# A change to a kernel

A Trainium2 kernel in raw Bass. Each change is traced through the code before it is run; then its result is given, and at the end why.

## The inputs

From the reference program:

~~~python
D_MODEL = 1024
BATCH = 1
SEQ = 256
DEPTH = 1
DEC_BATCH = 1
DEC_SEQ = 1024
PAST_LEN = 512
GRID_W = 64
HEAD_DIM = 64
ATTN_SCALE = HEAD_DIM ** -0.5
EPS = 1e-6
NA_HEADS = 8
NA_WIDTH = NA_HEADS * HEAD_DIM
NA_KH = 8
NA_KW = 16
NA_QCB = 16
NA_KCB = 32
NA_NCB = GRID_W // NA_QCB
WA_Q_HEADS = 8
WA_KV_HEADS = 2
WA_GROUP = WA_Q_HEADS // WA_KV_HEADS
WA_WIDTH = WA_Q_HEADS * HEAD_DIM
WA_KV_WIDTH = WA_KV_HEADS * HEAD_DIM
WINDOW = 128
WA_BLOCK = 128
ROPE_HALF = HEAD_DIM // 2
ROPE_BASE = 10000.0
IN_SPLITS = (NA_WIDTH, NA_WIDTH, NA_WIDTH, NA_WIDTH,
             WA_WIDTH, WA_KV_WIDTH, WA_KV_WIDTH, WA_WIDTH,
             D_MODEL, D_MODEL)
D_IN = 4 * NA_WIDTH + 2 * WA_WIDTH + 2 * WA_KV_WIDTH + 2 * D_MODEL
kernel_name = "hybrid_natten_swa_diffusion_step"
_drawn_inputs = setup_inputs
def setup_inputs(seed: int = 0) -> dict:
    key = jax.random.key(seed)
    ks = jax.random.split(key, 20)
    f32 = jnp.float32
    nrm = lambda k, shp, s: jax.random.normal(k, shp, f32) * s
    return {
        "x_prompt": nrm(ks[0], (BATCH, SEQ, D_MODEL), 1.0),
        "x_sample": nrm(ks[1], (DEC_BATCH, DEC_SEQ, D_MODEL), 1.0),
        "cache_a_k": nrm(ks[2], (DEC_BATCH, DEPTH, PAST_LEN, NA_HEADS, HEAD_DIM), 1.0),
        "cache_a_v": nrm(ks[3], (DEC_BATCH, DEPTH, PAST_LEN, NA_HEADS, HEAD_DIM), 1.0),
        "cache_b_k": nrm(ks[4], (DEC_BATCH, DEPTH, PAST_LEN, WA_KV_HEADS, HEAD_DIM), 1.0),
        "cache_b_v": nrm(ks[5], (DEC_BATCH, DEPTH, PAST_LEN, WA_KV_HEADS, HEAD_DIM), 1.0),
        "c": nrm(ks[6], (DEC_BATCH, D_MODEL), 1.0),
        "c_ctx": nrm(ks[7], (D_MODEL,), 1.0),
        "w_ada": nrm(ks[8], (DEPTH, D_MODEL, 3 * D_MODEL), D_MODEL ** -0.5),
        "b_ada": nrm(ks[9], (DEPTH, 3 * D_MODEL), 0.02),
        "w_in": nrm(ks[10], (DEPTH, D_MODEL, D_IN), D_MODEL ** -0.5),
        "rpb_a": nrm(ks[11], (DEPTH, NA_HEADS, 2 * NA_KH - 1, 2 * NA_KW - 1), 0.1),
        "sink_b": nrm(ks[12], (DEPTH, WA_Q_HEADS), 0.5),
        "w_br_a": nrm(ks[13], (DEPTH, NA_WIDTH, D_MODEL), NA_WIDTH ** -0.5),
        "w_br_b": nrm(ks[14], (DEPTH, WA_WIDTH, D_MODEL), WA_WIDTH ** -0.5),
        "w_out": nrm(ks[15], (DEPTH, D_MODEL, D_MODEL), D_MODEL ** -0.5),
        "final_norm_g": 1.0 + nrm(ks[16], (D_MODEL,), 0.02),
    }
def setup_inputs(seed=0):
    import zlib
    import numpy as np
    out = dict(_drawn_inputs(seed))
    spreads = {}
    factors = {'cache_a_k': 3.364,
     'cache_a_v': 3.015,
     'cache_b_k': 3.808,
     'cache_b_v': 3.406,
     'rpb_a': 64.0,
     'sink_b': 28.856,
     'final_norm_g': 8.197}
    for name, (base, spread) in spreads.items():
        noise = np.random.default_rng([zlib.crc32(name.encode()), seed]).standard_normal(out[name].shape)
        drawn = base * np.exp(spread * noise) if base else spread * noise
        out[name] = __import__('jax').numpy.asarray(drawn.astype(out[name].dtype))
    for name, factor in factors.items():
        out[name] = (out[name] * factor).astype(out[name].dtype)
    return out
~~~

## The kernel

This version passes the check below. Parts that the changes do not touch are left out, as marked.

~~~python
from contextlib import ExitStack
import numpy as np
import concourse.bass as bass
from concourse import mybir
F32 = mybir.dt.float32
F32R = mybir.dt.float32r
ALU = mybir.AluOpType
ACT = mybir.ActivationFunctionType
AX = mybir.AxisListType
P = 128
D = 1024
KD = D // P
LAT, PROMPT = 1024, 256
TOK = LAT + PROMPT
PAST = 512
HD = 64
# ... lines 17 to 19 left out
QR, QC = 8, 16
KR, KC = 12, 32
# ... lines 22 to 28 left out
NB = KR * KC
SW = PAST + NB
PAIRS = 4
EPS = 1e-6
QSCALE = -(HD ** -0.5)
BIG = 1e30
VH = 10
UNIT = 320
UNITS = TOK // UNIT
GROUPS = [(0, 512), (512, 512), (1024, 256)]
# ... lines 39 to 44 left out
def split_mm(eng, out, lhs, rhs, n_k, begun=None):
    for k in range(n_k):
        for i, (a, b) in enumerate(((0, 0), (0, 1), (1, 0))):
            mm = eng.matmul(out, lhs(a, k), rhs(b, k), start=(k == 0 and i == 0), stop=(k == n_k - 1 and i == 2))
            if begun is not None and k == 0 and i == 0:
                mm.then_inc(begun, 1)
    return mm
def split(eng, hi, lo, src, one, hi_sem, hi_value, lo_sem):
    eng.tensor_tensor(hi, src, one[:, :].to_broadcast(list(src.shape)), ALU.mult).then_inc(hi_sem, 1)
    eng.wait_ge(hi_sem, hi_value)
    eng.tensor_tensor(lo, src, hi.bitcast(F32), ALU.subtract).then_inc(lo_sem, 1)
def startup(nc, io, hm, ident, wv, wkb):
    with ExitStack() as ctx:
        def sb(name, shape, dt=F32):
            return ctx.enter_context(nc.sbuf_tensor(name, shape, dt))
        def ps(name, shape):
            return ctx.enter_context(nc.psum_tensor(name, shape, F32))
# ... lines 62 to 73 stand in the diff
        modc = sb("modc", [P, 2 * KD, 2])
        modf = sb("modf", [P, 2 * KD, 2])
        ss = sb("ss", [P, 12])
        rms = sb("rms", [P, 12])
        rstd = sb("rstd", [P, 12])
        epsc = sb("epsc", [P, 1])
        one = sb("one", [P, 1])
        mod_ps = ps("mod_ps", [P, 4, 512])
        t_ps = ps("t_ps", [P, 2, 512])
        junk = ps("junk", [P, D])
        small_in, ident_in, kraw_in, eps_set = sem("small_in"), sem("ident_in"), sem("kraw_in"), sem("eps_set")
# ... lines 85 to 87 left out
        silu_done, wada_used, mod_row, mod_t, mod_c, mod_ready = (
            sem(n) for n in ("silu_done", "wada_used", "mod_row", "mod_t", "mod_c", "mod_ready"))
        sq_done, rms_done, rstd_done, xn_done, xt_done = (
            sem(n) for n in ("sq_done", "rms_done", "rstd_done", "xn_done", "xt_done"))
        h_done, hi_done, lo_done, v_hi, v_lo, k_hi, k_lo = (
# ... lines 93 to 105 stand in the diff
                    sp.wait_ge(wada_used, i - 3)
                k, half = i // 2, i % 2
                sp.dma_start(wada[:, i % 4, :], io["w_ada"][k * P:(k + 1) * P, half * D:(half + 1) * D]
# ... lines 109 to 126 stand in the diff
            pool.memset(one[:, :], 1.0).then_inc(eps_set, 1)
            pool.wait_ge(eps_set, 2)
            for k in range(KD):
# ... lines 130 to 136 stand in the diff
            act.activation(scol[:, :, :], ccol[:, :, :], ACT.Silu).then_inc(silu_done, 1)
            act.wait_ge(eps_set, 1)
            def norms(g):
                t0, n = XG[g]
                act.wait_ge(x_in[g], 16)
# ... lines 142 to 148 stand in the diff
                               ).then_inc(rms_done, 1)
            norms(0)
            norms(1)
            act.wait_ge(mod_ready, 1)
            for i, (g, k) in enumerate(chunks):
# ... lines 154 to 156 left out
                act.wait_ge(xt_done, i + 1)
# ... lines 158 to 163 left out
        def _(pe):
            pe.wait_ge(silu_done, 1)
            for i in range(2 * KD):
                k, half = i // 2, i % 2
                pe.wait_ge(wada_in[i % 4], 16 * (i // 4 + 1))
                for c in range(2):
                    mm = pe.matmul(mod_ps[0:2, 2 * half + c, :], scol[:, k, :], wada[:, i % 4, c * 512:(c + 1) * 512],
                                   start=(k == 0), stop=(k == KD - 1))
                mm.then_inc(wada_used, 1)
# ... lines 173 to 186 stand in the diff
            def normalise(g):
                t0, n = XG[g]
                dve.wait_ge(rms_done, g + 1)
# ... lines 190 to 201 stand in the diff
                dve.tensor_tensor(modc[:, :, s], mod_ps[:, 0, 0:4 * KD].rearrange("p (b s) -> p b s", s=2)[:, :, s],
                                  bcol[:, :], ALU.add).then_inc(mod_c, 1)
# ... lines 204 to 206 left out
            for i, (g, k) in enumerate(chunks):
                if i == KD + 2:
                    normalise(2)
                t0, n = XG[g][0] * P, XG[g][1] * P
                dve.wait_ge(h_done, i + 1)
                dve.tensor_copy(hm[:, 0, k, t0:t0 + n], h32[:, i % 2, 0:n]).then_inc(hi_done, 1)
                dve.wait_ge(hi_done, i + 1)
# ... lines 214 to 220 stand in the diff
        def ps(name, shape):
            return ctx.enter_context(nc.psum_tensor(name, shape, F32))
        def sem(name):
            return nc.alloc_semaphore(name=name)
# ... lines 225 to 228 left out
        cos, sin = sb("cos_v", [P, LAT]), sb("sin_v", [P, LAT])
        raw, swp, rot = sb("raw_v", [P, 512]), sb("swp_v", [P, 512]), sb("rot_v", [P, 512])
        wgate = sb("wgate", [P, 2, D])
        gcc, gsc = sb("gcc", [P, KD, 2]), sb("gsc", [P, KD, 2])
# ... lines 233 to 238 stand in the diff
        mm_done, v_hi, v_lo, v_copy = sem("v_mm"), sem("v_hi2"), sem("v_lo2"), sem("v_copy")
        v_out = [sem(f"v_out{i}") for i in range(2)]
        vo_out = sem("vo_out")
        k_raw, k_swp, k_cos, k_sin, k_rot, k_hi, k_lo, k_copy, k_out = (
            sem(n) for n in ("k_raw", "k_swp", "k_cos", "k_sin", "k_rot", "kv_hi", "kv_lo", "k_copy", "k_out"))
        block = ctx.enter_context(nc.Block())
# ... lines 245 to 248 left out
        def _(sp):
            sp.dma_start(gcc[:, :, :], io["c_col"]).then_inc(small_in, 16)
            sp.dma_start(gb[:, :], io["b_gate"].to_broadcast([2, D])).then_inc(small_in, 16)
            sp.dma_start(cos[:, :], io["cos"]).then_inc(table_in, 16)
            sp.dma_start(sin[:, :], io["sin"]).then_inc(table_in, 16)
            def load_gate_weights(k):
# ... lines 255 to 260 stand in the diff
                             ).then_inc(v_out[t % 2], 16)
# ... lines 262 to 305 left out
        def _(act):
            act.wait_ge(small_in, 32)
            act.activation(gsc[:, :, :], gcc[:, :, :], ACT.Silu).then_inc(silu_done, 1)
            for u in range(NU):
# ... lines 310 to 316 left out
                act.activation(vst[:, t % 2, 5 * n:5 * n + 5, 0:HD],
                               v_ps[:, u % 4, 0:HW].rearrange("p (h c) -> p h c", c=HD), ACT.Copy).then_inc(v_hi, 1)
            for g, (t0, n) in enumerate(GROUPS):
                act.wait_ge(mm_done, NU + g + 1)
                if g == 1:
                    act.wait_ge(k_lo, 1)
                if g == 2:
                    act.wait_ge(k_lo, 2)
# ... lines 325 to 330 stand in the diff
                pool.tensor_tensor(swp[:, :], swp[:, :], sin[:, t0:t0 + n], ALU.mult).then_inc(k_sin, 1)
        @block.vector
        def _(dve):
            for u in range(NU):
# ... lines 335 to 337 left out
                dve.tensor_tensor(vst[:, t % 2, 5 * n:5 * n + 5, HD:],
                                  v_ps[:, u % 4, 0:HW].rearrange("p (h c) -> p h c", c=HD), hi.bitcast(F32),
                                  ALU.subtract).then_inc(v_lo, 1)
            dve.wait_ge(table_in, 32)
            for g, (t0, n) in enumerate(GROUPS):
                dve.wait_ge(k_raw, g + 1)
                if g < 2:
                    dve.tensor_tensor(rot[:, :], raw[:, :], cos[:, t0:t0 + n], ALU.mult).then_inc(k_cos, 1)
                    dve.stream_shuffle(swp[:, :], raw[:, :], SWAP16).then_inc(k_swp, 1)
                    dve.wait_ge(k_sin, g + 1)
                    dve.wait_ge(k_cos, g + 1)
                    dve.tensor_tensor(rot[:, :], rot[:, :], swp[:, :], ALU.add).then_inc(k_rot, 1)
                    dve.wait_ge(k_rot, g + 1)
                else:
                    dve.tensor_copy(kout[:, :], rot[:, 0:n]).then_inc(k_copy, 1)
                dve.tensor_copy(kst[:, 0, t0:t0 + n], rot[:, 0:n]).then_inc(k_hi, 1)
                dve.wait_ge(k_hi, g + 1)
                dve.tensor_tensor(kst[:, 1, t0:t0 + n], rot[:, 0:n], kst[:, 0, t0:t0 + n].bitcast(F32), ALU.subtract
                                  ).then_inc(k_lo, 1)
            dve.wait_ge(small_in, 32)
# ... lines 358 to 364 stand in the diff
            return ctx.enter_context(nc.sbuf_tensor(f"{name}_{branch}", shape, dt))
        def ps(name, shape):
# ... lines 367 to 375 stand in the diff
        kc = sb("kc", [P, 2, PAST], F32R)
        CH = 2 if A else 1
        vc = sb("vc", [P, PAST // P, CH, 2 * HD], F32R)
        vw = sb("vw", [P, 16 if A else 8, CH * 2 * HD], F32R)
        vp = sb("vp", [P, 2, CH * 2 * HD], F32R)
        pr = sb("pr", [P, 2, NB + PAST + NB])
        pt = sb("pt", [P, 2, 14 * P], F32R)
# ... lines 383 to 389 stand in the diff
        den = sb("den", [P, 2])
        rden = sb("rden", [P, 2])
        if A:
            rb = sb("rb", [P, BR, BC])
            comb = sb("comb", [P, 2, 2, NB])
            rowm = sb("rowm", [P, 2, KR])
            colm = sb("colm", [P, 3, KC])
            kout = sb("kout", [P, PROMPT])
        else:
            band = sb("band", [P, 3, NB])
            cos, sin = sb("cos", [P, LAT]), sb("sin", [P, LAT])
            raw, swp, rot = sb("raw", [P, 512]), sb("swp", [P, 512]), sb("rot", [P, 512])
            sink = sb("sink", [P, 8])
# ... lines 403 to 406 left out
        s_ps = ps("s_ps", [P, 4, 512])
        t_ps = ps("t_ps", [P, 2, 512])
        o_ps = ps("o_ps", [P, 512])
# ... lines 410 to 424 stand in the diff
        ckh, cvh = sem("ckh"), sem("cvh")
        proj_done, xa, xd, x_used = sem("proj_done"), sem("xa"), sem("xd"), sem("x_used")
# ... lines 427 to 435 left out
        r_raw, r_swp, r_cos, r_sin, r_rot = (sem(n) for n in ("r_raw", "r_swp", "r_cos", "r_sin", "r_rot"))
        nsk_done, ones_set = sem("nsk_done"), sem("ones_set")
        block = ctx.enter_context(nc.Block())
        base = 0 if A else PAIRS
# ... lines 440 to 455 left out
        def chunk_blocks(s):
            if s < 2:
                return [[(0, 0), (0, 1), (1, 0), (1, 1)]]
            if A:
# ... lines 460 to 462 left out
            ctx_ = [(kb, t) for kb in range(4) for t in (0, 1)]
# ... lines 464 to 488 stand in the diff
                    load_tile(1)
                sp.wait_ge(pvb_done, p * (STEPS - 2))
                if A:
# ... lines 492 to 500 left out
                else:
# ... lines 502 to 506 left out
                    for h in range(2):
                        for part in range(2):
                            r0 = HD * ((h + part) % 2)
                            sp.dma_start(kk[r0:r0 + HD, h, :].bitcast(F32), io["kb_d"][kv, part]).then_inc(kk_in, 16)
                if A:
                    sp.wait_ge(comb_done, p * 12)
# ... lines 513 to 541 stand in the diff
                        pool.wait_ge(rb_in, (p * 2 + h + 1) * 16)
                    if n >= 2:
                        pool.wait_ge(m_done, p * 2 * STEPS + 4 + [2, 6, 8, 10][n - 2])
                    for t in range(2):
                        b = rb[:, (4 if t == 0 else 0):(4 if t == 0 else 0) + KR, TYPE_OFF[ty] + 16:TYPE_OFF[ty] + 16 + KC]
                        c = comb[:, n % 2, t, :].rearrange("p (r c) -> p r c", c=KC)
                        rm = rowm[:, t, :].rearrange("p (r o) -> p r o", o=1).to_broadcast([P, KR, KC])
                        cm = colm[:, ty:ty + 1, :].to_broadcast([P, KR, KC])
# ... lines 550 to 558 stand in the diff
                    split_tile(2)
                    split_tile(3)
                    bias(0, 2)
# ... lines 562 to 593 stand in the diff
                    if s < 2:
                        h, cols = s, lambda ap: ap[..., LAT + t * P:LAT + (t + 1) * P]
                    elif A:
# ... lines 597 to 599 left out
                    r0 = HD * h
                    pe.matmul(out, cols(q1[:, h, :]), rhs(h, slice(0, P)), start=True, stop=False)
# ... lines 602 to 612 stand in the diff
                            mm = score(s, t, s_ps[:, 2 * t, 0:PROMPT], lambda h, r: kk[r, h, LAT:TOK])
                            continue
                        score(s, t, s_ps[:, 2 * t + s % 2, :], lambda h, r: kc[r, h, :])
                        if A:
                            j = (s - 2) % 4
                            mm = score(s, t, near_bank(s, t),
                                       lambda h, r: grid(kk[r, h, :], 4 * t, KR, KC0[j], KC))
                        else:
                            w0 = min(max(s - 3, 0), 5) * P
                            mm = score(s, t, near_bank(s, t), lambda h, r: kk[r, h, w0:w0 + NB])
                    mm.then_inc(s_done, 1)
# ... lines 624 to 672 left out
                unit(STEPS + 1)
# ... lines 674 to 704 stand in the diff
                if A:
# ... lines 706 to 770 left out
        def _(dve):
            if not A:
                dve.wait_ge(const_in, 64)
                dve.tensor_scalar(nsink[:, :], sink[:, :], -1.0, None, ALU.mult).then_inc(nsk_done, 1)
                dve.wait_ge(nsk_done, 1)
            with dve.Fori(0, PAIRS) as p:
                if not A:
                    dve.tensor_copy(nsk[:, :], nsink[:, bass.ds(p * 2, 2)]).then_inc(nsk_done, 1)
# ... lines 779 to 793 stand in the diff
                        dve.tensor_copy(tiled(q1[HD:P, 1, tok]), rows(bank[HD:P, :])).then_inc(xd, 1)
                        dve.wait_ge(xa, p * 9 + 2 * n + 1)
                        dve.tensor_copy(tiled(q1[HD:P, 0, tok]), rows(bank[0:HD, :])).then_inc(xd, 1)
                        dve.tensor_tensor(tiled(q2[0:HD, tok]), rows(bank[0:HD, :]), tiled(q1[0:HD, 0, tok]).bitcast(F32),
                                          ALU.subtract)
                        dve.wait_ge(xa, p * 9 + 2 * n + 2)
                        dve.wait_ge(xd, p * 9 + 2 * n + 1)
# ... lines 801 to 824 stand in the diff
                        dve.wait_ge(xd, p * 6 + 2 * n + 2)
                        for h in range(2):
                            r = slice(h * HD, (h + 1) * HD)
                            last = dve.tensor_tensor(q2[r, tok], rot[r, 0:tn], q1[r, h, tok].bitcast(F32), ALU.subtract)
                        last.then_inc(x_used, 1)
# ... lines 830 to 918 left out
def finish(nc, io):
    with ExitStack() as ctx:
        def sb(name, shape, dt=F32):
            return ctx.enter_context(nc.sbuf_tensor(f"{name}_f", shape, dt))
        def sem(name):
            return nc.alloc_semaphore(name=f"{name}_f")
        CT = 256
# ... lines 926 to 937 left out
        ss, rms, rstd = sb("ss", [P, 2]), sb("rms", [P, 2]), sb("rstd", [P, 2])
        epsc = sb("eps", [P, 1])
        b_ps = ctx.enter_context(nc.psum_tensor("b_ps", [P, 2, 2, 512], F32))
        y_ps = ctx.enter_context(nc.psum_tensor("y_ps", [P, 2, D], F32))
        w_in = [sem(f"w_in{s}") for s in range(4)]
        w_hi, w_lo_dve, w_lo_pool = sem("w_hi"), sem("w_lo_dve"), sem("w_lo_pool")
# ... lines 944 to 1136 left out
        def _(dve):
# ... lines 1138 to 1156 left out
            def body(i, first, last):
# ... lines 1158 to 1175 left out
                for e in range(2):
# ... lines 1177 to 1179 left out
                    for n in range(2):
                        half = slice(n * 512, (n + 1) * 512)
                        dve.wait_ge(y_mm, i * 4 + 2 * e + n + 1)
                        dve.tensor_tensor(y[:, e, half], y_ps[:, e, half], gate[:, half], ALU.mult).then_inc(gated, 1)
# ... lines 1184 to 1186 left out
                    dve.reciprocal(rstd[:, e:e + 1], rms[:, e:e + 1]).then_inc(r_done, 1)
                    dve.wait_ge(r_done, i * 2 + e + 1)
                    dve.scalar_tensor_tensor(out=y[:, e, :], in0=y[:, e, :], scalar=rstd[:, e:e + 1], in1=gain[:, :],
                                             op0=ALU.mult, op1=ALU.mult).then_inc(y_done, 1)
            turns(dve, body)
def build(nc, io):
    before = nc.snapshot_sems()
# ... lines 1194 to 1208 stand in the diff
    qr, qc = np.arange(P) // QC, np.arange(P) % QC
    row = np.zeros((P, 2, KR), np.float32)
    for t in range(2):
        r, kr = QR * t + qr[:, None], 4 * t + np.arange(KR)[None]
        start = np.clip(r - NA_KH // 2, 0, ROWS - NA_KH)
        row[:, t] = np.where((kr >= start) & (kr < start + NA_KH), 0.0, BIG)
    col = np.zeros((P, 3, KC), np.float32)
    for ty, j in enumerate(TYPE_BLOCK):
        q, kc = j * QC + qc[:, None], KC0[j] + np.arange(KC)[None]
        start = np.clip(q - NA_KW // 2, 0, GRID_W - NA_KW)
        col[:, ty] = np.where((kc >= start) & (kc < start + NA_KW), 0.0, BIG)
    band = np.zeros((P, 3, NB), np.float32)
# ... lines 1221 to 1228 left out
    cos, sin = np.cos(ang).astype(np.float32), np.sin(ang).astype(np.float32)
    c["cos"] = np.tile(np.concatenate([cos, cos], 1).reshape(HD, LAT), (2, 1))
    c["sin"] = np.tile(np.concatenate([-sin, sin], 1).reshape(HD, LAT), (2, 1))
    c["rowmask"], c["colmask"], c["band"] = row, col, band
    return c
def layout(x_prompt, x_sample, cache_a_k, cache_a_v, cache_b_k, cache_b_v, c, c_ctx, w_ada, b_ada, w_in, rpb_a,
           sink_b, w_br_a, w_br_b, w_out, final_norm_g):
    f = lambda a: np.asarray(a)
    a = constants()
    a["x"] = np.concatenate([f(x_sample)[0], f(x_prompt)[0]])
    a["c_col"] = np.stack([f(c)[0], f(c_ctx)], -1).reshape(KD, P, 2).transpose(1, 0, 2)
    a["b_col"] = f(b_ada)[0, :2 * D].reshape(2 * KD, P).T
# ... lines 1241 to 1247 stand in the diff
    a["w_br"] = np.concatenate([f(w)[0].reshape(4, P, KD, P).transpose(2, 1, 0, 3) for w in (w_br_a, w_br_b)], 2
                               ).reshape(KD, P, D)
    a["w_out"] = f(w_out)[0].reshape(KD, P, D).transpose(1, 0, 2)
    a["cka"] = f(cache_a_k)[0, 0].transpose(1, 2, 0).reshape(PAIRS, P, PAST)
# ... lines 1252 to 1266 left out
def kernel(**inputs):
# ... lines 1268 to 1271 left out
    io = {}
    for name, a in arrays.items():
        io[name[3:]] = nc.dram_tensor(name, list(a.shape), mybir.dt.from_np(a.dtype), kind="ExternalInput").ap()
    for name, shape in SCRATCH.items():
        io[name] = nc.dram_tensor(name, shape, F32, kind="Internal").ap()
    for name, shape in OUTS.items():
        io[name] = nc.dram_tensor(name, shape, F32, kind="ExternalOutput").ap()
# ... lines 1279 to 1285 left out
~~~

## The check

Each version is built for the chip and then run in the instruction-level simulator with its race detector on. The run must end, and the outputs must be finite and agree with the reference within bounds. A version can fail by a data race, a semaphore race, a deadlock, NaN or inf, wrong values, a read of memory that it has not written, or a refusal by the build. The simulator fills memory that was never written with NaN and refuses most reads of bytes that still belong to an earlier tile. The race detector takes semaphore waits and drains, with what follows from them, as order. Queue order serves between TensorE's matmuls and transposes, except in the row-tile case below; on another engine it does not order a compute instruction's write after an earlier compute instruction's read, whatever the distance. It also counts as data races, when nothing orders them, two engines on one PSUM bank and 32-partition quadrant, reads included; two matmuls from different row tiles of one tiling mode into one bank and quadrant; and two Pool instructions in which different Q7 cores both read or both write the same 16 partitions, the cores being counted from each operand's start partition. A wait on an engine's compute instruction covers its earlier compute instructions. Most reads of SBUF or PSUM bytes last written under another tensor's name are refused, padding included.

## Change 1, to the kernel above

~~~diff
--- before.py
+++ after.py
@@ -62,12 +62,12 @@
         def sem(name):
             return nc.alloc_semaphore(name=name)
         XG = [(0, 4), (4, 4), (8, 2)]
-        x = sb("x", [P, 2, 4, D])
+        x4, x2 = sb("x4", [P, 2, 4, D]), sb("x2", [P, 2, D])
         wada = sb("wada", [P, 4, D])
         vraw = sb("vraw", [P, 2, VH * HD])
-        kraw = sb("kraw", [P, D])
         h32 = sb("h32", [P, 2, 512])
-        modrow = sb("modrow", [2, 2 * D])
+        modrow = wada[0:2, 0:2, :].rearrange("p a b -> p (a b)")
+        kraw = wada[:, 3, :]
         ccol = sb("ccol", [P, KD, 2])
         scol = sb("scol", [P, KD, 2])
         bcol = sb("bcol", [P, 2 * KD])
@@ -93,13 +93,13 @@
             sem(n) for n in ("h_done", "hi_done", "lo_done", "v_hi", "v_lo", "k_hi", "k_lo"))
         block = ctx.enter_context(nc.Block())
         chunks = [(g, k) for g in range(3) for k in range(KD)]
+        def x(g):
+            return x4[:, g, :, :] if g < 2 else x2
         @block.sync
         def _(sp):
             def load_x(g):
                 t0, n = XG[g]
-                if g == 2:
-                    sp.wait_ge(xt_done, KD)
-                sp.dma_start(x[:, g % 2, 0:n, :], io["x"][t0 * P:(t0 + n) * P, :].rearrange("(t p) d -> p t d", p=P)
+                sp.dma_start(x(g)[:, :, :], io["x"][t0 * P:(t0 + n) * P, :].rearrange("(t p) d -> p t d", p=P)
                              ).then_inc(x_in[g], 16)
             def load_wada(i):
                 if i >= 4:
@@ -109,18 +109,20 @@
                              ).then_inc(wada_in[i % 4], 16)
             sp.dma_start(ccol[:, :, :], io["c_col"]).then_inc(small_in, 16)
             sp.dma_start(bcol[:, :], io["b_col"]).then_inc(small_in, 16)
-            sp.dma_start(ident[:, :], io["ident"]).then_inc(ident_in, 16)
-            load_x(0)
             for i in range(2 * KD):
                 load_wada(i)
-                if i == 7:
-                    load_x(1)
+                if i == KD:
+                    load_x(0)
+            sp.dma_start(ident[:, :], io["ident"]).then_inc(ident_in, 16)
+            load_x(1)
             for k in range(KD):
                 if k >= 2:
                     sp.wait_ge(v_lo, k - 1)
                 sp.dma_start(vraw[:, k % 2, :], io["w_v"][:, k, :]).then_inc(vraw_in[k % 2], 16)
-            sp.dma_start(kraw[:, :], io["w_kb"]).then_inc(kraw_in, 16)
-            load_x(2)
+                if k == 2:
+                    load_x(2)
+            sp.wait_ge(wada_used, 2 * KD)
+            sp.dma_start(kraw, io["w_kb"]).then_inc(kraw_in, 16)
         @block.gpsimd
         def _(pool):
             pool.memset(epsc[:, :], EPS).then_inc(eps_set, 1)
@@ -130,7 +132,7 @@
                 pool.wait_ge(vraw_in[k % 2], 16 * (k // 2 + 1))
                 split(pool, wv[:, 0, k, :], wv[:, 1, k, :], vraw[:, k % 2, :], one, v_hi, k + 1, v_lo)
             pool.wait_ge(kraw_in, 16)
-            split(pool, wkb[:, 0, :], wkb[:, 1, :], kraw[:, :], one, k_hi, 1, k_lo)
+            split(pool, wkb[:, 0, :], wkb[:, 1, :], kraw, one, k_hi, 1, k_lo)
         @block.scalar
         def _(act):
             act.wait_ge(small_in, 32)
@@ -142,7 +144,7 @@
                 for t in range(n):
                     if t0 + t > 0:
                         act.wait_ge(sq_done, t0 + t)
-                    act.activation(junk[:, :], x[:, g % 2, t, :], ACT.Square, accum_out=ss[:, t0 + t:t0 + t + 1]
+                    act.activation(junk[:, :], x(g)[:, t, :], ACT.Square, accum_out=ss[:, t0 + t:t0 + t + 1]
                                    ).then_inc(sq_done, 1)
                 act.wait_ge(sq_done, t0 + n)
                 act.activation(rms[:, t0:t0 + n], ss[:, t0:t0 + n], ACT.Sqrt, bias=epsc[:, 0:1], scale=1.0 / D
@@ -173,14 +175,14 @@
             pe.wait_ge(ident_in, 16)
             pe.wait_ge(mod_row, 1)
             for b in range(2 * KD):
-                mm = pe.transpose(mod_ps[:, 0, 2 * b:2 * b + 2], modrow[0:2, b * P:(b + 1) * P], ident[0:2, 0:2])
+                mm = pe.transpose(mod_ps[:, 0, 2 * b:2 * b + 2], modrow[:, b * P:(b + 1) * P], ident[0:2, 0:2])
             mm.then_inc(mod_t, 1)
             for i, (g, k) in enumerate(chunks):
                 pe.wait_ge(xn_done, XG[g][0] + XG[g][1])
                 if i >= 2:
                     pe.wait_ge(h_done, i - 1)
                 for t in range(XG[g][1]):
-                    mm = pe.transpose(t_ps[:, i % 2, t * P:(t + 1) * P], x[:, g % 2, t, k * P:(k + 1) * P], ident[:, :])
+                    mm = pe.transpose(t_ps[:, i % 2, t * P:(t + 1) * P], x(g)[:, t, k * P:(k + 1) * P], ident[:, :])
                 mm.then_inc(xt_done, 1)
         @block.vector
         def _(dve):
@@ -190,12 +192,12 @@
                 dve.reciprocal(rstd[:, t0:t0 + n], rms[:, t0:t0 + n]).then_inc(rstd_done, 1)
                 dve.wait_ge(rstd_done, g + 1)
                 for t in range(n):
-                    dve.tensor_scalar(x[:, g % 2, t, :], x[:, g % 2, t, :], rstd[:, t0 + t:t0 + t + 1], None, ALU.mult
+                    dve.tensor_scalar(x(g)[:, t, :], x(g)[:, t, :], rstd[:, t0 + t:t0 + t + 1], None, ALU.mult
                                       ).then_inc(xn_done, 1)
             normalise(0)
             normalise(1)
             dve.wait_ge(wada_used, 2 * KD)
-            dve.tensor_copy(modrow[:, :], mod_ps[0:2, :, :].rearrange("p a b -> p (a b)")).then_inc(mod_row, 1)
+            dve.tensor_copy(modrow, mod_ps[0:2, :, :].rearrange("p a b -> p (a b)")).then_inc(mod_row, 1)
             dve.wait_ge(mod_t, 1)
             dve.wait_ge(small_in, 32)
             for s in range(2):
@@ -214,7 +216,7 @@
                 dve.tensor_tensor(hm[:, 1, k, t0:t0 + n], h32[:, i % 2, 0:n], hm[:, 0, k, t0:t0 + n].bitcast(F32),
                                   ALU.subtract).then_inc(lo_done, 1)
 SWAP16 = [(i + 16) % 32 for i in range(32)]
-def values(nc, io, hm, wv, wkb):
+def values(nc, io, hm, wv, wkb, wq, craw):
     with ExitStack() as ctx:
         def sb(name, shape, dt=F32):
             return ctx.enter_context(nc.sbuf_tensor(name, shape, dt))
@@ -233,6 +235,8 @@
         gb, grow = sb("gb", [2, D]), sb("grow", [2, D])
         v_ps = ps("v_ps", [P, 4, 512])
         g_ps = ps("g_ps", [P, 2, 512])
+        one = sb("one_v", [P, 1])
+        ones_set, q_in, q_hi, q_lo = sem("v_ones"), sem("v_q_in"), sem("v_q_hi"), sem("v_q_lo")
         small_in, table_in, silu_done = sem("v_small_in"), sem("v_table_in"), sem("v_silu")
         wg_in = [sem(f"wg_in{i}") for i in range(2)]
         wg_used, g_row, g_out = sem("wg_used"), sem("g_row"), sem("g_out")
@@ -255,6 +259,7 @@
                 sp.dma_start(wgate[:, k % 2, :], io["w_ada"][k * P:(k + 1) * P, 2 * D:3 * D]).then_inc(wg_in[k % 2], 16)
             load_gate_weights(0)
             load_gate_weights(1)
+            sp.dma_start(craw[:, :], io["w_q"][0]).then_inc(q_in, 16)
             for t in range(TT):
                 sp.wait_ge(v_lo, 2 * t + 2)
                 sp.dma_start(io["v_d"][t * P:(t + 1) * P, :], vst[:, t % 2, :, :].rearrange("p h c -> p (h c)").bitcast(F32)
@@ -325,6 +330,10 @@
                 act.activation((rot if g == 2 else raw)[:, 0:n], v_ps[:, (NU + g) % 4, 0:n], ACT.Copy).then_inc(k_raw, 1)
         @block.gpsimd
         def _(pool):
+            pool.memset(one[:, :], 1.0).then_inc(ones_set, 1)
+            pool.wait_ge(ones_set, 1)
+            pool.wait_ge(q_in, 16)
+            split(pool, wq[:, 0, :], wq[:, 1, :], craw[:, :], one, q_hi, 1, q_lo)
             pool.wait_ge(table_in, 32)
             for g, (t0, n) in enumerate(GROUPS[:2]):
                 pool.wait_ge(k_swp, g + 1)
@@ -358,7 +367,7 @@
             dve.wait_ge(wg_used, KD)
             dve.tensor_tensor(grow[:, :], g_ps[0:2, :, :].rearrange("p a b -> p (a b)"), gb[:, :], ALU.add
                               ).then_inc(g_row, 1)
-def pairs(nc, io, hm, ident, branch):
+def pairs(nc, io, hm, ident, wq, craw, branch):
     A = branch == "a"
     with ExitStack() as ctx:
         def sb(name, shape, dt=F32):
@@ -367,9 +376,8 @@
             return ctx.enter_context(nc.psum_tensor(f"{name}_{branch}", shape, F32))
         def sem(name):
             return nc.alloc_semaphore(name=f"{name}_{branch}")
-        w = sb("w", [P, 3, 2, D], F32R)
+        wkg = sb("wkg", [P, 2, 2, D], F32R)
         wraw = sb("wraw", [P, D])
-        craw = sb("craw", [P, D])
         q1 = sb("q1", [P, 2, TOK], F32R)
         q2 = sb("q2", [P, TOK], F32R)
         kk = sb("kk", [P, 2, TOK], F32R)
@@ -383,7 +391,7 @@
         ost = sb("ost", [P, TOK])
         gst = sb("gst", [P, 2, UNIT])
         otmp = sb("otmp", [HD, 2 * P])
-        one, qscale = sb("one", [P, 1]), sb("qscale", [P, 1])
+        one = sb("one", [P, 1])
         mn = sb("mn", [P, 2])
         nm = sb("nm", [P, 2])
         mx = sb("mx", [P, 2])
@@ -410,15 +418,23 @@
         d_ps = ps("d_ps", [P, 512])
         PROJ = 2 if A else 1
         TILES = PROJ + GPP
-        SLOT = [0, 1, 2, 0, 1] if A else [0, 1, 2, 1]
+        SLOT = [0, 1, 2, 1, 2] if A else [0, 1, 2, 1]
         NG = PROJ * 3
+        if A:
+            PROJECTED = [(0, 0, 0), (0, 1, 1), (0, 2, 2), (1, 2, 3), (1, 0, 1), (1, 1, 3)]
+        else:
+            PROJECTED = [(0, 2, 0), (0, 0, 1), (0, 1, 3)]
+        PROMPT_READY = 4 if A else 1
+        def wt(i, part, k):
+            w = wq if i == 0 else wkg[:, SLOT[i] - 1]
+            return w[:, part, k * P:(k + 1) * P]
         def slot_free(i):
             last = max([k for k in range(i) if SLOT[k] == SLOT[i]] or
                        [k - TILES for k in range(TILES) if SLOT[k] == SLOT[i]])
             return max(last + 2, 0)
         w_in, q_in = sem("w_in"), sem("q_in")
         craw_in, w_hi, w_lo = sem("craw_in"), sem("w_hi"), sem("w_lo")
-        w_begun, w_scaled = sem("w_begun"), sem("w_scaled")
+        w_begun = sem("w_begun")
         c_split = sem("c_split")
         const_in, vw_in, kk_in = sem("const_in"), sem("vw_in"), sem("kk_in")
         rb_in, comb_t, comb_done = sem("rb_in"), sem("comb_t"), sem("comb_done")
@@ -464,25 +480,15 @@
             return [ctx_[0:4], ctx_[4:8], near[0:4], near[4:6]]
         @block.sync
         def _(sp):
-            if A:
-                sp.dma_start(rowm[:, :, :], io["rowmask"]).then_inc(const_in, 16)
-                sp.dma_start(colm[:, :, :], io["colmask"]).then_inc(const_in, 16)
-            else:
-                sp.dma_start(band[:, :, :], io["band"]).then_inc(const_in, 16)
-                sp.dma_start(cos[:, :], io["cos"]).then_inc(const_in, 16)
-                sp.dma_start(sin[:, :], io["sin"]).then_inc(const_in, 16)
-                sp.dma_start(sink[:, :], io["sink"].to_broadcast([P, 8])).then_inc(const_in, 16)
             with sp.Fori(0, PAIRS) as p:
                 def load_tile(i):
                     if i < PROJ:
                         src = io["w_k" + branch][p]
                     else:
                         src = io["w_gate"][(p + base) * GPP + (i - PROJ)]
-                    sp.wait_ge(w_lo, p * TILES + i)
+                    sp.wait_ge(w_lo, p * TILES + i - 1 if i > 1 else p * TILES)
                     sp.dma_start(wraw[:, :], src).then_inc(w_in, 16)
-                sp.wait_ge(c_split, p * 3)
-                sp.dma_start(craw[:, :], io["w_q" + branch][p]).then_inc(q_in, 16)
-                sp.wait_ge(w_lo, p * TILES + 1)
+                sp.wait_ge(w_lo, p * TILES)
                 sp.dma_start(craw[:, 0:PAST], io["ck" + branch][p]).then_inc(craw_in, 16)
                 sp.dma_start(craw[:, PAST:PAST + 4 * CH * HD], io["cv" + branch][p]).then_inc(craw_in, 16)
                 if A:
@@ -513,29 +519,29 @@
                     sp.dma_start(rb[:, :, :], io["bias"][p * 2]).then_inc(rb_in, 16)
                 for i in range(PROJ, TILES):
                     load_tile(i)
+                    if i == PROJ:
+                        src = io["w_q"][p + base + 1]
+                        sp.wait_ge(c_split, p * 3 + 3)
+                        sp.dma_start(craw[:, :], src).then_inc(q_in, 16)
                 if A:
                     sp.wait_ge(comb_done, p * 12 + 6)
                     sp.dma_start(rb[:, :, :], io["bias"][p * 2 + 1]).then_inc(rb_in, 16)
         @block.gpsimd
         def _(pool):
             pool.memset(one[:, :], 1.0).then_inc(ones_set, 1)
-            pool.memset(qscale[:, :], QSCALE).then_inc(ones_set, 1)
-            pool.wait_ge(ones_set, 2)
-            pool.wait_ge(const_in, 32 if A else 64)
+            pool.wait_ge(ones_set, 1)
+            if A:
+                pool.wait_ge(const_in, 32)
             with pool.Fori(0, PAIRS) as p:
                 def split_tile(i):
-                    slot = SLOT[i]
-                    if i > 0:
-                        raw_w = wraw[:, :]
-                        pool.wait_ge(w_in, (p * (TILES - 1) + i) * 16)
-                    else:
-                        raw_w = craw[:, :]
-                        pool.wait_ge(q_in, (p + 1) * 16)
-                        pool.tensor_tensor(raw_w, raw_w, qscale[:, :].to_broadcast([P, D]), ALU.mult
-                                           ).then_inc(w_scaled, 1)
-                        pool.wait_ge(w_scaled, p + 1)
+                    pool.wait_ge(w_in, (p * (TILES - 1) + i) * 16)
                     pool.wait_ge(w_begun, p * TILES + slot_free(i))
-                    split(pool, w[:, slot, 0, :], w[:, slot, 1, :], raw_w, one, w_hi, p * TILES + i + 1, w_lo)
+                    w = wkg[:, SLOT[i] - 1]
+                    split(pool, w[:, 0, :], w[:, 1, :], wraw[:, :], one, w_hi, p * TILES + i, w_lo)
+                def split_next_q():
+                    pool.wait_ge(q_in, (p + 1) * 16)
+                    pool.wait_ge(w_begun, p * TILES + 2)
+                    split(pool, wq[:, 0, :], wq[:, 1, :], craw[:, :], one, w_hi, (p + 1) * TILES, w_lo)
                 def bias(h, ty):
                     n = 3 * h + ty
                     if ty == 0:
@@ -550,9 +556,8 @@
                         pool.tensor_tensor(c, rm, b, ALU.subtract).then_inc(comb_t, 1)
                         pool.wait_ge(comb_t, p * 12 + 2 * n + t + 1)
                         pool.tensor_tensor(c, c, cm, ALU.add).then_inc(comb_done, 1)
-                for i in range(PROJ):
-                    split_tile(i)
                 if A:
+                    split_tile(1)
                     pool.wait_ge(m_done, p * 2 * STEPS)
                     bias(0, 0)
                     bias(0, 1)
@@ -562,32 +567,33 @@
                     bias(1, 0)
                     bias(1, 1)
                     split_tile(4)
+                    split_next_q()
                     bias(1, 2)
                 else:
-                    for g in range(2):
-                        pool.wait_ge(r_swp, p * 2 + g + 1)
-                        pool.tensor_tensor(swp[:, :], swp[:, :], sin[:, g * 512:(g + 1) * 512], ALU.mult).then_inc(r_sin, 1)
                     for i in range(PROJ, TILES):
                         split_tile(i)
+                    split_next_q()
         @block.tensor
         def _(pe):
             with pe.Fori(0, PAIRS) as p:
                 pe.wait_ge(exp_done, p * 2 * STEPS)
                 for n in range(NG):
-                    i, (t0, tn) = n // 3, GROUPS[n % 3]
+                    i, g, bank = PROJECTED[n]
+                    t0, tn = GROUPS[g]
                     if n % 3 == 0:
-                        pe.wait_ge(w_lo, p * TILES + i + 1)
-                    if n >= 4:
-                        pe.wait_ge(x_used, p * NG + n - 3)
-                    mm = split_mm(pe, s_ps[:, n % 4, 0:tn], lambda a, k: w[:, SLOT[i], a, k * P:(k + 1) * P],
+                        pe.wait_ge(w_lo, p * TILES + i)
+                    earlier = [m for m in range(n) if PROJECTED[m][2] == bank]
+                    if earlier:
+                        pe.wait_ge(x_used, p * NG + earlier[-1] + 1)
+                    mm = split_mm(pe, s_ps[:, bank, 0:tn], lambda a, k: wt(i, a, k),
                                   lambda b, k: hm[:, b, k, t0:t0 + tn], KD, w_begun if n % 3 == 0 else None)
                     mm.then_inc(proj_done, 1)
                 def unit(u):
                     i, t0 = PROJ + u // UNITS, (u % UNITS) * UNIT
                     if u % UNITS == 0:
-                        pe.wait_ge(w_lo, p * TILES + i + 1)
+                        pe.wait_ge(w_lo, p * TILES + i)
                     pe.wait_ge(g_done, p * GPP * UNITS + u)
-                    mm = split_mm(pe, d_ps[:, 0:UNIT], lambda a, k: w[:, SLOT[i], a, k * P:(k + 1) * P],
+                    mm = split_mm(pe, d_ps[:, 0:UNIT], lambda a, k: wt(i, a, k),
                                   lambda b, k: hm[:, b, k, t0:t0 + UNIT], KD, w_begun if u % UNITS == 0 else None)
                     mm.then_inc(d_done, 1)
                 def score(s, t, out, rhs):
@@ -602,11 +608,13 @@
                     return pe.matmul(out, cols(q2[r0:r0 + HD, :]), rhs(h, slice(r0, r0 + HD)), start=False, stop=True)
                 def scores(s):
                     if s == 0:
-                        pe.wait_ge(x_used, p * NG + NG)
-                        pe.wait_ge(c_split, p * 3 + 3)
+                        pe.wait_ge(x_used, p * NG + PROMPT_READY)
                         if not A:
                             pe.wait_ge(kk_in, (p + 1) * 64)
                     else:
+                        if s == 2:
+                            pe.wait_ge(x_used, p * NG + NG)
+                            pe.wait_ge(c_split, p * 3 + 3)
                         pe.wait_ge(exp_done, p * 2 * STEPS + 2 * s)
                     for t in range(2):
                         if s < 2:
@@ -674,31 +682,44 @@
                 weighted(STEPS - 1, 1)
         @block.scalar
         def _(act):
+            if A:
+                act.dma_start(rowm[:, :, :], io["rowmask"]).then_inc(const_in, 16)
+                act.dma_start(colm[:, :, :], io["colmask"]).then_inc(const_in, 16)
+            else:
+                act.dma_start(sink[:, :], io["sink"].to_broadcast([P, 8])).then_inc(const_in, 16)
+                act.dma_start(cos[:, :], io["cos"]).then_inc(const_in, 16)
+                act.dma_start(sin[:, :], io["sin"]).then_inc(const_in, 16)
+                act.dma_start(band[:, :, :], io["band"]).then_inc(const_in, 16)
             with act.Fori(0, PAIRS) as p:
                 act.wait_ge(craw_in, (p + 1) * 32)
                 for h in range(2):
                     r0 = HD * h
-                    act.activation(kc[r0:r0 + HD, h, :], craw[r0:r0 + HD, 0:PAST], ACT.Copy).then_inc(ckh, 1)
+                    act.activation(kc[r0:r0 + HD, h, :], craw[r0:r0 + HD, 0:PAST], ACT.Copy,
+                                   scale=QSCALE if A else 1.0).then_inc(ckh, 1)
                 act.activation(vc[:, :, :, 0:HD],
                                craw[:, PAST:PAST + 4 * CH * HD].rearrange("p (b h c) -> p b h c", h=CH, c=HD),
                                ACT.Copy).then_inc(cvh, 1)
                 for n in range(NG):
-                    t0, tn = GROUPS[n % 3]
-                    tok, bank = slice(t0, t0 + tn), s_ps[:, n % 4, 0:tn]
+                    _, g, bank = PROJECTED[n]
+                    t0, tn = GROUPS[g]
+                    tok, bank = slice(t0, t0 + tn), s_ps[:, bank, 0:tn]
                     act.wait_ge(proj_done, p * NG + n + 1)
                     if A and n < 3:
                         act.activation(tiled(q1[0:HD, 0, tok]), rows(bank[0:HD, :]), ACT.Copy).then_inc(xa, 1)
                         act.wait_ge(xd, p * 9 + 2 * n + 1)
                         act.activation(tiled(q1[0:HD, 1, tok]), rows(bank[HD:P, :]), ACT.Copy).then_inc(xa, 1)
                     elif A:
-                        act.activation(kk[0:HD, 0, tok], bank[0:HD, :], ACT.Copy).then_inc(xa, 1)
+                        act.activation(kk[0:HD, 0, tok], bank[0:HD, :], ACT.Copy, scale=QSCALE).then_inc(xa, 1)
                     else:
-                        act.wait_ge(x_used, p * NG + n)
-                        act.activation((rot if n == 2 else raw)[:, 0:tn], bank, ACT.Copy).then_inc(r_raw, 1)
-                        if n < 2:
-                            act.wait_ge(r_rot, p * 2 + n + 1)
+                        if g == 2:
+                            act.wait_ge(x_used, p * NG)
                         else:
-                            act.wait_ge(r_raw, p * 3 + 3)
+                            act.wait_ge(r_swp, p * 2 + g)
+                        act.activation((rot if g == 2 else raw)[:, 0:tn], bank, ACT.Copy, scale=QSCALE).then_inc(r_raw, 1)
+                        if g == 2:
+                            act.wait_ge(r_raw, p * 3 + n + 1)
+                        else:
+                            act.wait_ge(r_rot, p * 2 + g + 1)
                         for h in range(2):
                             act.activation(q1[0:HD, h, tok], rot[h * HD:(h + 1) * HD, 0:tn], ACT.Copy
                                            ).then_inc(xa, 1)
@@ -779,15 +800,17 @@
                 for h in range(2):
                     r0, r1 = HD * h, HD * (1 - h)
                     dve.wait_ge(ckh, p * 2 + h + 1)
-                    dve.tensor_tensor(kc[r1:r1 + HD, h, :], craw[r0:r0 + HD, 0:PAST],
-                                      kc[r0:r0 + HD, h, :].bitcast(F32), ALU.subtract).then_inc(c_split, 1)
+                    dve.scalar_tensor_tensor(out=kc[r1:r1 + HD, h, :], in0=craw[r0:r0 + HD, 0:PAST],
+                                             scalar=QSCALE if A else 1.0, in1=kc[r0:r0 + HD, h, :].bitcast(F32),
+                                             op0=ALU.mult, op1=ALU.subtract).then_inc(c_split, 1)
                 dve.wait_ge(cvh, p + 1)
                 dve.tensor_tensor(vc[:, :, :, HD:],
                                   craw[:, PAST:PAST + 4 * CH * HD].rearrange("p (b h c) -> p b h c", h=CH, c=HD),
                                   vc[:, :, :, 0:HD].bitcast(F32), ALU.subtract).then_inc(c_split, 1)
                 for n in range(NG):
-                    t0, tn = GROUPS[n % 3]
-                    tok, bank = slice(t0, t0 + tn), s_ps[:, n % 4, 0:tn]
+                    _, g, bank = PROJECTED[n]
+                    t0, tn = GROUPS[g]
+                    tok, bank = slice(t0, t0 + tn), s_ps[:, bank, 0:tn]
                     if A:
                         dve.wait_ge(proj_done, p * NG + n + 1)
                     if A and n < 3:
@@ -801,24 +824,29 @@
                         dve.tensor_tensor(tiled(q2[HD:P, tok]), rows(bank[HD:P, :]), tiled(q1[HD:P, 1, tok]).bitcast(F32),
                                           ALU.subtract).then_inc(x_used, 1)
                     elif A:
-                        dve.tensor_copy(kk[HD:P, 1, tok], bank[HD:P, :]).then_inc(xd, 1)
+                        dve.tensor_scalar(kk[HD:P, 1, tok], bank[HD:P, :], QSCALE, None, ALU.mult).then_inc(xd, 1)
                         dve.wait_ge(xa, p * 9 + n + 4)
                         dve.wait_ge(xd, p * 9 + n + 4)
-                        if n == 5:
+                        if g == 2:
                             dve.wait_ge(ko_out, p * 16)
                             dve.tensor_copy(kout[:, :], bank).then_inc(ko_done, 1)
-                        dve.tensor_tensor(kk[HD:P, 0, tok], bank[0:HD, :], kk[0:HD, 0, tok].bitcast(F32), ALU.subtract)
-                        dve.tensor_tensor(kk[0:HD, 1, tok], bank[HD:P, :], kk[HD:P, 1, tok].bitcast(F32), ALU.subtract
-                                          ).then_inc(x_used, 1)
+                        for h in range(2):
+                            r = slice(h * HD, (h + 1) * HD)
+                            last = dve.scalar_tensor_tensor(
+                                out=kk[(1 - h) * HD:(2 - h) * HD, h, tok], in0=bank[r, :], scalar=QSCALE,
+                                in1=kk[r, h, tok].bitcast(F32), op0=ALU.mult, op1=ALU.subtract)
+                        last.then_inc(x_used, 1)
                     else:
                         dve.wait_ge(r_raw, p * 3 + n + 1)
-                        if n < 2:
+                        if g < 2:
                             dve.tensor_tensor(rot[:, :], raw[:, :], cos[:, tok], ALU.mult).then_inc(r_cos, 1)
                             dve.stream_shuffle(swp[:, :], raw[:, :], SWAP16).then_inc(r_swp, 1)
-                            dve.wait_ge(r_sin, p * 2 + n + 1)
-                            dve.wait_ge(r_cos, p * 2 + n + 1)
+                            dve.wait_ge(r_swp, p * 2 + g + 1)
+                            dve.tensor_tensor(swp[:, :], swp[:, :], sin[:, tok], ALU.mult).then_inc(r_sin, 1)
+                            dve.wait_ge(r_sin, p * 2 + g + 1)
+                            dve.wait_ge(r_cos, p * 2 + g + 1)
                             dve.tensor_tensor(rot[:, :], rot[:, :], swp[:, :], ALU.add).then_inc(r_rot, 1)
-                            dve.wait_ge(r_rot, p * 2 + n + 1)
+                            dve.wait_ge(r_rot, p * 2 + g + 1)
                         for h in range(2):
                             dve.tensor_copy(q1[HD:P, h, tok], rot[h * HD:(h + 1) * HD, 0:tn]).then_inc(xd, 1)
                         dve.wait_ge(xa, p * 6 + 2 * n + 2)
@@ -1194,15 +1222,17 @@
     with ExitStack() as ctx:
         hm = ctx.enter_context(nc.sbuf_tensor("h", [P, 2, KD, TOK], F32R))
         ident = ctx.enter_context(nc.sbuf_tensor("ident_sb", [P, P], F32))
+        wq = ctx.enter_context(nc.sbuf_tensor("wq", [P, 2, D], F32R))
+        craw = ctx.enter_context(nc.sbuf_tensor("craw", [P, D], F32))
         with ExitStack() as first:
             wv = first.enter_context(nc.sbuf_tensor("wv", [P, 2, KD, VH * HD], F32R))
             wkb = first.enter_context(nc.sbuf_tensor("wkb", [P, 2, D], F32R))
             startup(nc, io, hm, ident, wv, wkb)
-            values(nc, io, hm, wv, wkb)
-        pairs(nc, io, hm, ident, "a")
+            values(nc, io, hm, wv, wkb, wq, craw)
+        pairs(nc, io, hm, ident, wq, craw, "a")
         nc.clear_and_free_semaphores(nc.allocated_since(before))
         nc.all_engine_barrier()
-        pairs(nc, io, hm, ident, "b")
+        pairs(nc, io, hm, ident, wq, craw, "b")
     finish(nc, io)
 def constants():
     c = {"ident": np.eye(P, dtype=np.float32)}
@@ -1241,7 +1271,8 @@
     a["b_gate"] = f(b_ada)[:, 2 * D:]
     a["w_ada"] = f(w_ada)[0]
     blocks = f(w_in)[0].reshape(KD, P, -1, P).transpose(2, 1, 0, 3).reshape(-1, P, D)
-    a["w_qa"], a["w_ka"], a["w_qb"], a["w_kb"] = blocks[0:4], blocks[4:8], blocks[16:20], blocks[20]
+    a["w_q"] = np.concatenate([blocks[0:4], blocks[16:20], np.zeros_like(blocks[0:1])])
+    a["w_ka"], a["w_kb"] = blocks[4:8], blocks[20]
     a["w_gate"] = np.concatenate([blocks[12:16], blocks[22:26], blocks[26:42]])
     cols = f(w_in)[0].reshape(KD, P, -1).transpose(1, 0, 2)
     a["w_v"] = np.concatenate([cols[:, :, 1024:1536], cols[:, :, 2688:2816]], -1)
~~~

### Trace

1. Hunks in order.
- `x` becomes `x4`, `x2`; `modrow` aliases `wada` slots 0-1 (partitions 0-1), `kraw` slot 3.
- `x(g)` helper; the `xt_done` wait before `load_x(2)` goes.
- Startup loads reordered; `kraw` load behind `wada_used`.
- Pool, ACT, PE, DVE uses renamed.
- `values` gains `one_v`, four semaphores, a `craw` load of `w_q[0]` and a Pool split into `wq`.
- `pairs`: `w` becomes `wkg` plus `wq`; new `SLOT`, `PROJECTED`, `PROMPT_READY`; `w_scaled` goes.
- SP: constants move to ACT; `w_lo` counts shift; next Q weights load into `craw`.
- Pool: `split_next_q`; the B `sin` multiply moves to DVE.
- PE: banks from `PROJECTED`; `scores` waits split between s=0 and s=2.
- ACT, DVE: `QSCALE` on `kc`, `kk` (A), `raw`/`rot` (B); new B waits.
- `build`, `layout`: `wq`, `craw` global; `w_q` has 9 blocks.

2. Startup aliases. The `modrow` write follows `dve.wait_ge(wada_used, 2 * KD)`. That count is 16 matmul completions, each behind `wada_in`, so every read and load of slots 0-1 is over. The `kraw` load has the same wait on SP. PE reads `modrow` after `mod_row`. Both aliases are views of `wada`, one name. `x2` has its own bytes, so the dropped wait guards nothing. Is there a cycle? `load_x(0)` follows `load_wada(8)`, which needs `wada_used` 5; PE needs only `silu_done`, raised before `norms(0)`. No cycle. Space per partition: +8 KiB `x2`, −4 `kraw`, −8 `modrow`, +8 `wq`, +4 `craw`. In `pairs`, `w` 24 + `craw` 4 becomes 16 + 8 + 4, equal.

3. `values`. DMA into `craw`, `q_in` 16, Pool split after `ones_set`. Both Pool operands start at partition 0, so each core keeps its partitions. Readers in `pairs` lie past the block end.

4. `w_lo` counts, A (`TILES` = 5, four `wraw` tiles plus next Q per trip). Pool order: tiles 1, 2, 3, 4, next Q, giving 5p+1 to 5p+5. `w_hi` waits 5p+i and (p+1)·5 match. PE waits `p * TILES + i`: p=0, i=0 needs 0; p=1, i=0 needs 5, the next-Q split; p=3, i=4 needs 19. `load_tile(i)` waits 5p+i−1 for i>1, the split of the previous `wraw` tile; i=1 waits 5p, past tile 4 of p−1. B (`TILES` = 4, from `SLOT`): tiles 1-3 then next Q, 4p+1 to 4p+4. The counts agree.

5. Slots. `slot_free` for A: i=1 gives last −2, so 0, waiting `w_begun` 5p (tile 4 of p−1 begun, so tile 3 finished by matmul order, which the Trainium skill's "TensorE: Matmul & The Clock Gate" states for starts and ends). i=2: last −1, 5p+1. i=3: 5p+3; i=4: 5p+4. B: i=1 last −1, 4p+1; i=2 last −2, 4p; i=3, 4p+3. `split_next_q` waits `p * TILES + 2`, tile 1 begun, so the `wq` reads are over. Each wait names a tile PE reaches without that split.

6. `craw`. Cache load after `w_lo` p·TILES, the end of the next-Q reads. Q load after `c_split` 3p+3; the DVE increments follow `ckh` and `cvh`, so the ACT reads are covered. Index p+base+1 reaches 3+4+1 = 8, the zero block; A's p=3 loads block 4, which B's p=0 uses. In B, SP waits `c_split` before tile 2 loads, and `c_split` depends only on `craw_in`. Nothing blocks.

7. A banks: n=0..5 use 0, 1, 2, 3, 1, 3. n=4 waits `x_used` +2, n=5 waits +4; `x_used` +4 follows `xa` p·9+7. `scores(0)` writes banks 0 and 2 after `x_used` +4, which covers n=0 and n=2, prompt Q (n=2) and prompt K (n=3). Banks 1 and 3 are still being evacuated. With `o_ps`, `d_ps`, `t_ps`, the eight banks are full, so `near_bank` uses `s_ps` too, only from s=2 behind `x_used` +6. Step 1 also writes banks 0 and 2, behind `exp_done`. `kout` copies the unscaled bank at g=2 after `xa`; ACT at quadrants 0-1 and DVE at 2-3 start as before, and DVE touches 0-1 only after `xa`.

8. Scale. A: Q unscaled, `kc` and `kk` scaled by −0.125, hi and lo alike; a power of two, exact. B: Q scaled at the copy, rotation is linear, `kc` scale 1.0. One factor per score either way.

9. Operands. `scalar_tensor_tensor` for `kc`: `in0` and `in1` both start at r0, so the start-partition refusal of the skill's "VectorE: DVE Perf Modes" is avoided. For `kk`: one PSUM input, both at `r`.

10. B, `raw` and `swp`. n=1 (g=0): ACT waits `r_swp` 2p, n=2 (g=1) waits 2p+1, the shuffle that last read `raw`; it covers the earlier `cos` multiply. The shuffle of n=2 writes `swp` after `r_rot` was waited for n=1. The `sin` multiply follows `r_swp`; `const_in` 64 is waited on DVE at the top. Banks 0, 1, 3; `scores(0)` writes bank 0 after `x_used` +1, which follows `xa` +2.

11. B, `rot`. Order is g=2, 0, 1. n=0: ACT writes `rot` after `x_used` 3p. ACT reads it twice (`xa` 6p+1, 6p+2). DVE waits `r_raw`, copies `rot` to `q1`, waits `xa` and `xd` 6p+2, then:
`last = dve.tensor_tensor(q2[r, tok], rot[r, 0:tn], q1[r, h, tok].bitcast(F32), ALU.subtract)`, `last.then_inc(x_used, 1)`.
n=1: DVE waits `r_raw` 3p+2, then writes `dve.tensor_tensor(rot[:, :], raw[:, :], cos[:, tok], ...)`. Is this write ordered after the two `q2` subtractions that read `rot`?

12. Before the change, `act.wait_ge(x_used, p * NG + n)` preceded every `r_raw` increment, so DVE's `r_raw` wait carried its own `x_used`. Now the g<2 branch waits only `r_swp` p·2+g. At p=0, n=1 that value is 0. The other ACT waits before that increment are `proj_done` 2 and `r_raw` 1. PE's n=1 uses bank 1 with `earlier` empty, so it waits on no `x_used`. DVE's own waits reach `xd` 2, the copies, which precede the subtractions. No wait names the subtractions before the write. The check does not take DVE queue order as ordering a write after an earlier read. At n=2 the same holds: `r_swp` 2p+1 is the n=1 shuffle, ACT's `r_rot` wait is also earlier than the n=1 subtractions, bank 3 has no earlier user. The unordered pair is the read of `rot[r, 0:256]` and the write of `rot[:, :]`.

13. Remaining places. The omitted attention bodies may depend on the removed early `x_used` and `c_split` waits; those lines are left out. B's Pool drops `const_in`; its printed work reads no constant.

14. Weighing. Startup, `values` and branch A show closed waits, matching counts and no cycle. The first fault in printed lines is in branch B, p=0, n=1: DVE rewrites `rot` with nothing ordering it after its own reads from n=0. This holds on every schedule, since no semaphore chain exists. The forecast is a data race on `rot`.

Verdict before the run: it fails with a data race (chance of passing: 7 in 100).

### Result

The version failed with a data race.

~~~text
RaceCondition: Single-core race (core 0)
WRITE(rot_b) without proper synchronization with prior op READ(rot_b) which is DVE instruction #704, but this WRITE is only synchronized with DVE instructions through #703.
Prior Instruction I-5544 : DVE TensorTensor wait:S[xd_b]>=R[DVE_tmp_5540] out=[dt.float32r@q2_b_set+1024:[[1280, 64], [1, 256]]] in=[dt.float32@rot_b_set:[[512, 64], [1, 256]], dt.float32@q1_b_set+1024:[[2560, 64], [1, 256]]] op=AluOpType.subtract 
Current Instruction I-5549 : DVE TensorTensor wait:S[r_raw_b]>=R[DVE_tmp_5546] out=[dt.float32@rot_b_set:[[512, 128], [1, 512]]] in=[dt.float32@raw_b_set:[[512, 128], [1, 512]], dt.float32@cos_b_set:[[1024, 128], [1, 512]]] op=AluOpType.mult  update:S[r_cos_b]++1
~~~

## Trying a fix

Step 12 found this fault. I-5544, DVE #704, is the `q2` subtraction reading `rot_b` columns 0 to 255; I-5549 is the `cos` multiply, ordered only through #703. The multiply needs DVE's own `x_used` count; waiting there, for n=1 and n=2, leaves ACT's early `raw` copy free.

~~~diff
--- before.py
+++ after.py
@@ -840,4 +840,5 @@
                         dve.wait_ge(r_raw, p * 3 + n + 1)
                         if g < 2:
+                            dve.wait_ge(x_used, p * NG + n)
                             dve.tensor_tensor(rot[:, :], raw[:, :], cos[:, tok], ALU.mult).then_inc(r_cos, 1)
                             dve.stream_shuffle(swp[:, :], raw[:, :], SWAP16).then_inc(r_swp, 1)
~~~

With `NG` = 3 the wait asks for 3p+1 at n=1 and 3p+2 at n=2, counts that DVE's preceding subtractions have already been issued to raise, so it cannot deadlock. Each increment sits on the second subtraction and covers the first. The `raw`, `swp` and `xa` chains stay closed, and no space is added. The remaining risk is a hidden fault in branch B's left-out attention body, likely small. Chance of passing: 85 in 100.

The patched version passed the check.

The run confirms that the wait at the `cos` multiply closes the reported race and that nothing else in the check fails; the patched version was not run on a chip. The patch cures the fault: DVE waits on its own finished subtractions. It keeps the whole change. Restoring ACT's `x_used` wait was another place. The n=2 wait was not tested alone.

## Why change 1 failed

The deciding rule comes from the check's description: off TensorE, queue order does not order a compute instruction's write after an earlier compute instruction's read. In the passing kernel `act.wait_ge(x_used, p * NG + n)` stood before each `r_raw` increment, so DVE's wait on `r_raw` carried its own finished subtractions back to it. Harm on a chip is unsettled: the Trainium skill's "VectorE: DVE Perf Modes" measures stale same-engine reads after writes, the opposite order, and its model of held instructions would hold this multiply, whose inputs start in quadrant 0 after a subtraction that read from quadrant 2, until the earlier VectorE instructions have finished. By that model a chip kept the order before the patch too; the patch states it with a semaphore, which the check takes as order.

The trace in hindsight. Step 12 decided it. Its n = 2 case was not run separately; in the patched version the added wait covers it at 3p+2.

Three statements overreach without changing a conclusion. Step 2, "PE needs only `silu_done`": it also waits `wada_in[i % 4]`. Step 6, "`c_split` depends only on `craw_in`": B's DVE first waits `const_in` 64 and `nsk_done` 1. Step 12, "The other ACT waits before that increment are `proj_done` 2 and `r_raw` 1": `craw_in` 32 and `x_used` 0 also precede.

Left-out lines carried step 4 (`TILES` inferred from `SLOT`) and step 7 (`near_bank`, a guess). The patched version passing shows that neither these nor step 13's doubt hid a fault that the check finds.

To carry over. When a cross-engine wait is replaced by a narrower one, list every instruction the old wait ordered, including what it carried back to the engine that raised it. Here that means checking that each VectorE rewrite of a reused buffer is still ordered after VectorE's own last read of it by waits or drains, directly or through another engine.
